# A change to a kernel

A Trainium2 kernel in raw Bass. Each change is traced through the code before it is run; then its result is given, and at the end why.

## The inputs

From the reference program:

~~~python
D_MODEL = 1024
BATCH = 1
SEQ = 512
DEPTH = 1
SSM_WIDTH = 512
SSM_GROUP = 16
SSM_GROUPS = SSM_WIDTH // SSM_GROUP
SSM_STATE = 64
DT_MIN = 0.001
DT_MAX = 0.1
N_HEADS = 8
N_KV_HEADS = 2
HEAD_DIM = 64
Q_PER_KV = N_HEADS // N_KV_HEADS
ATTN_WIDTH = N_HEADS * HEAD_DIM
KV_WIDTH = N_KV_HEADS * HEAD_DIM
WINDOW = 128
BLOCK = 128
SPLITS = (SSM_WIDTH,
          SSM_WIDTH + ATTN_WIDTH,
          SSM_WIDTH + ATTN_WIDTH + KV_WIDTH,
          SSM_WIDTH + ATTN_WIDTH + 2 * KV_WIDTH,
          SSM_WIDTH + ATTN_WIDTH + 2 * KV_WIDTH + D_MODEL)
IN_COLS = SSM_WIDTH + ATTN_WIDTH + 2 * KV_WIDTH + 2 * D_MODEL
N_GROUPS = 4
EXPERTS_PER_GROUP = 4
N_EXPERTS = N_GROUPS * EXPERTS_PER_GROUP
TOP_K = 2
D_EXPERT = 256
EPS = 1e-6
NEG = -1e30
kernel_name = "hybrid_s5_swa_sink_hmoe"
~~~

The reference program's inputs, by name, type and shape:

~~~text
x: float32 [1, 512, 1024]
norm_mix: float32 [1, 1024]
w_in: float32 [1, 1024, 3328]
ssm_lam_re: float32 [1, 32, 64]
ssm_lam_im: float32 [1, 32, 64]
ssm_log_dt: float32 [1, 32]
ssm_b_re: float32 [1, 32, 64, 16]
ssm_b_im: float32 [1, 32, 64, 16]
ssm_c_re: float32 [1, 32, 16, 64]
ssm_c_im: float32 [1, 32, 16, 64]
ssm_d: float32 [1, 512]
w_ssm_glu_val: float32 [1, 512, 1024]
w_ssm_glu_gate: float32 [1, 512, 1024]
q_norm: float32 [1, 64]
k_norm: float32 [1, 64]
attn_sinks: float32 [1, 8]
w_attn_up: float32 [1, 512, 1024]
w_out: float32 [1, 1024, 1024]
norm_ffn: float32 [1, 1024]
w_coarse: float32 [1, 1024, 4]
w_fine: float32 [1, 1024, 16]
w_expert_up: float32 [1, 16, 1024, 512]
w_expert_down: float32 [1, 16, 256, 1024]
~~~

## The kernel

This version passes the check below. Parts that the changes do not touch are left out, as marked.

~~~python
import math
from contextlib import ExitStack
import concourse.bass as bass
from concourse import mybir
F32 = mybir.dt.float32
F32R = mybir.dt.float32r
I32 = mybir.dt.int32
U32 = mybir.dt.uint32
ALU = mybir.AluOpType
ACT = mybir.ActivationFunctionType
AX_X = mybir.AxisListType.X
P = 128
# ... lines 13 to 19 left out
def hybrid_layer(nc, x, norm_mix, w_in, lam_re, lam_im, log_dt, b_re, b_im, c_re, c_im, d_skip,
                 w_glu_val, w_glu_gate, q_norm, k_norm, sinks, w_attn_up, w_out, norm_ffn,
                 w_coarse, w_fine, w_up, w_down, out):
    SEQ, D = x.shape[1], x.shape[2]
    DC = D // P
    TT = SEQ // P
    SSM_W = d_skip.shape[1]
    CT_ = SSM_W // P
    GROUPS, STATE = lam_re.shape[1], lam_re.shape[2]
    GCH = b_re.shape[3]
    ST = GROUPS * STATE // P
    SPC = ST // CT_
    SUB = 4
    CH = SEQ // SUB
    TCH = 2 * GCH
    HEADS, HD = sinks.shape[1], q_norm.shape[1]
    KVH = 2
    QPK = HEADS // KVH
    AW = HEADS * HD
    KW = KVH * HD
    NG = w_coarse.shape[2]
    NE = w_fine.shape[2]
    EPG = NE // NG
    DE = w_down.shape[2]
    UP_N = 2 * DE
    CAP = P
    MORE = SEQ // CAP - 1
    LISTS = [0, 2, NE // 2, NE]
    NQ = 2 * KVH * QPK // 2
    assert CH == P and TCH * SUB == P and SPC * TCH == P and HD * 2 == P and UP_N == 512
    h2_rows = nc.dram_tensor("h2_rows", [SEQ, D], F32, kind="Internal").ap()
    y_rows = nc.dram_tensor("y_rows", [NE * CAP, D], F32, kind="Internal").ap()
    y_all = nc.dram_tensor("y_all", [NE * SEQ, D], F32, kind="Internal").ap()
    with ExitStack() as ctx:
        def sb(name, shape, dt=F32):
            return ctx.enter_context(nc.sbuf_tensor(name, shape, dt))
        def sem(name):
            return ctx.enter_context(nc.semaphore(name))
        SLOT = DC * 512
        DOWN = 2 * D
# ... lines 60 to 66 stand in the diff
        arenas = [sb("arena_front", [P, n_front]), sb("arena_back", [P, sum(sizes.values()) - n_front])]
        at, off = {}, 0
        for name, n in sizes.items():
            at[name] = off
            off += n
        def part(name, start, size, /, **dims):
            o = at[name] + start
            v = arenas[0][:, o:o + size] if name in front else arenas[1][:, o - n_front:o - n_front + size]
            if dims:
                v = v.rearrange("row (%s) -> row %s" % (" ".join(dims), " ".join(dims)),
                                **{k: d for k, d in list(dims.items())[1:]})
            return v
        def rounded(name, where, start, shape):
            return nc.alloc_sbuf_tensor_at(name, shape, F32R, offset=arena_at + 4 * (at[where] + start))
        raw = [part("raw", s * PIECE, PIECE) for s in range(2)]
        places = [("pair", 0), ("pair", 2 * PIECE), ("ht", 0), ("ht", 2 * PIECE)]
        split = rounded("split", "pair", 0, [P, 2, 2, 2, PIECE])
# ... lines 84 to 86 left out
        h_high = rounded("h_high", "ht", 0, [P, DC, SEQ])
        h_low = rounded("h_low", "ht", SLOT, [P, DC, SEQ])
        m_high = rounded("m_high", "gs", 0, [P, DC, SEQ])
        m_low = rounded("m_low", "ga", 0, [P, DC, SEQ])
        down = [part("ssm", s * DOWN, DOWN, k=2, n=D) for s in range(2)]
        up_high = [rounded(f"up_high{s}", "gs", s * SLOT, [P, SLOT]) for s in range(2)]
        down_high = [rounded(f"down_high{s}", "ssm", (2 + s) * DOWN, [P, DOWN]) for s in range(2)]
        down_low = [rounded(f"down_low{s}", "ssm", s * DOWN, [P, DOWN]) for s in range(2)]
        x_in = part("gs", 0, SLOT, t=TT, d=D)
        xn = part("ga", 0, SLOT, t=TT, d=D)
        mix_gain = part("qy", 0, D)
        ffn_gain = part("kt", 0, D)
        x2 = part("uz", 0, SLOT, t=TT, d=D)
        ts_gate = part("gs", 0, SLOT, m=DC, t=SEQ)
        ta_gate = part("ga", 0, SLOT, m=DC, t=SEQ)
        uT = part("uz", 0, CT_ * 512, c=CT_, j=SUB, n=CH)
        zT = part("uz", 0, CT_ * 512, c=CT_, t=SEQ)
        qT = part("qy", 0, 4 * 512, h=4, t=SEQ)
        u4 = part("u4", 0, ST * CH, s=ST, n=CH)
        qk_raw = [part("att", 256 * i, 256, h=4, d=HD) for i in range(2)]
        qk_sq = [part("att", 512 + 256 * i, 256, h=4, d=HD) for i in range(2)]
        qk_nrm = [part("att", 1024 + 256 * i, 256, h=4, d=HD) for i in range(4)]
        v_tok = part("v", 0, TT * KW, t=TT, n=KW)
        kT = part("kt", 0, KVH * SEQ, g=KVH, t=SEQ)
        probs = [part("att", 1024 * i, 1024, h=QPK, k=2 * P) for i in range(2)]
        pT = part("att", 2048, 1024, f=2, h=QPK, q=P)
        def R(i):
            return part("att", i * P, P)[0:ST, :]
        o = 0
        ssm = {}
        for name, n in [("Bre", 512), ("Bim", 512), ("Cre", 512), ("Cim", 512), ("CL", 2 * SPC * (SUB + 1) * TCH), ("toep", 512), ("Ec", 512), ("Es", 512),
                        ("w1T", 1024), ("w1", 1024)] + [(f"t{i}", 512) for i in range(4)] + [("Sre", 512), ("Sim", 512)]:
            ssm[name] = (o, n)
            o += n
        def spart(name, start=0, size=None, /, **dims):
            return part("ssm", ssm[name][0] + start, size or ssm[name][1], **dims)
        Bre, Bim = (spart(n, s=ST, c=TCH) for n in ("Bre", "Bim"))
        Cre, Cim = (spart(n, s=ST, c=TCH) for n in ("Cre", "Cim"))
        NCL = SPC * (SUB + 1) * TCH
        CLre, CLim = (spart("CL", f * NCL, NCL, s=SPC, j=SUB + 1, c=TCH) for f in range(2))
        toep = spart("toep", q=SPC, n=SUB * TCH)
        Ec, Es = spart("Ec", q=SPC, n=CH), spart("Es", q=SPC, n=CH)
        w1T = spart("w1T", f=2, q=SPC, n=P)
        w1 = spart("w1", f=2, q=SPC, i=SUB, c=TCH)
        tb = [spart(f"t{i}", q=SPC, n=CH) for i in range(4)]
        Sre, Sim = spart("Sre", q=SPC, n=CH), spart("Sim", q=SPC, n=CH)
        xg = [part("raw", D * i, D) for i in range(2)]
# ... lines 134 to 139 stand in the diff
        actT = part("att", 1280 + 2 * D, 256, k=2, n=P)
# ... lines 141 to 147 stand in the diff
        ones = sb("ones", [P, P])
        slot_no = sb("slot_no", [P, CAP])
        neg_dist = sb("neg_dist", [P, 2 * P])
        tok_id = sb("tok_id", [P, TT])
        e_no = sb("e_no", [P, NE])
        e_rev = sb("e_rev", [P, NE])
        par_i = sb("par_i", [P, 1], I32)
        par = sb("par", [P, 3])
        half_col = sb("half_col", [P, 16])
        halfpi = sb("halfpi", [P, 1])
        d_col = sb("d_col", [P, CT_])
        qg = sb("qg", [P, 3])
        sink = sb("sink", [P, HEADS])
        ssq = sb("ssq", [P, 2 * TT])
        rstd = sb("rstd", [P, 2 * TT])
        qss = sb("qss", [P, 3 * TT, 4])
        qrs = sb("qrs", [P, 3 * TT, 4])
        ldt = sb("ldt", [ST, 2, 2])
        prm = sb("prm", [P, 7, ST])
        b_raw = spart("Sre", 0, 512, f=2, s=ST, h=GCH)
        c_raw = spart("Sim", 0, 512, f=2, c=CT_, p=STATE)
        c_exp = part("ga", 0, 1024, f=2, c=CT_, g=2, p=STATE)
# ... lines 170 to 176 stand in the diff
        rt = part("att", 0, 12 * TT * NE, f=12, t=TT, e=NE)
        lg = part("att", 768, TT * (NG + NE), t=TT, n=NG + NE)
        rs_ = sb("rs_", [P, 16, TT])
        tg = rounded("tg", "att", 1024, [P, NE, TT, 4])
        pos = sb("pos", [P, NE, TT])
        cnt = sb("cnt", [P, NE])
        flag_f = sb("flag_f", [P, 1])
        flag = sb("flag", [1, 1], I32)
        idx_all = sb("idx_all", [P, NE], U32)
        gate_all = sb("gate_all", [P, NE])
        idx = sb("idx", [P, 2], U32)
        gate = sb("gate", [P, 1])
        dest = sb("dest", [P, 2, TT], U32)
# ... lines 190 to 193 left out
        sc = [bank("sc0"), bank("sc1")]
# ... lines 195 to 207 left out
        sq_done = sem("sq_done")
        var_done = sem("var_done")
        rstd_done = sem("rstd_done")
# ... lines 211 to 224 left out
        rot_done, pow_ready = sem("rot_done"), sem("pow_ready")
        e_done = sem("e_done")
        w1_done, w1T_done, cl_done, toep_done = (sem(n) for n in ("w1_done", "w1T_done", "cl_done", "toep_done"))
        bu_full, bu_read, S_done = sem("bu_full"), sem("bu_read"), sem("S_done")
        y_full, y_evac, z_full, yv_done = (sem(n) for n in ("y_full", "y_evac", "z_full", "yv_done"))
# ... lines 230 to 236 stand in the diff
        dve_chain, act_chain, pool_chain = sem("dve_chain"), sem("act_chain"), sem("pool_chain")
        pick_done, idx_full, idx_done = (sem(n) for n in ("pick_done", "idx_full", "idx_done"))
        gathered = [sem("gathered0"), sem("gathered1")]
        y_stored = [sem("y_stored0"), sem("y_stored1")]
# ... lines 241 to 261 left out
        for i in range(2 * DC + 1):
# ... lines 263 to 268 left out
            if i % 2 == 1:
                tp_order += [("pt", i // 2, f) for f in range(2 if i // 2 >= KVH else 1)]
# ... lines 271 to 277 left out
        G0 = KV0 + 2 * KW
        pieces = [("in", 0), ("in", 256), ("in", KV0), ("in", SSM_W), ("in", SSM_W + 256)] + \
                 [("in", G0 + 256 * i) for i in range(DC)] + [("merge", P * m) for m in range(DC)] + \
                 [("out", 256 * i) for i in range(D // 256)]
        NP = len(pieces)
        P_U, P_QKV, P_G, P_M, P_OUT = 0, 2, 5, 5 + DC, 5 + 2 * DC
        NOUT = NP - P_OUT
# ... lines 285 to 288 left out
        ring = [part(name, o, SLOT) for name, o in (places[split_place(P_OUT + e)] for e in range(4))]
        up_low = [rounded(f"up_low{e}", *places[split_place(P_OUT + e)], [P, SLOT]) for e in range(4)]
        def piece_size(n):
            return 3 * 512 if pieces[n][0] == "merge" else PIECE
        def piece_used(eng, n):
# ... lines 294 to 301 left out
            else:
                eng.wait_ge(pj_full, n_pj + NOUT * (TT - 1) + (n - P_OUT) // 2 * 2 + 2)
# ... lines 304 to 310 left out
        def split_high(n):
# ... lines 312 to 317 left out
            nc.scalar.activation(w_high[split_place(n)][:, 0:z], raw[n % 2][:, 0:z], ACT.Copy).then_inc(high_done, 1)
# ... lines 319 to 338 left out
        def bc(v, shape):
            return v.broadcast_to(shape)
# ... lines 341 to 343 left out
        def _(sp):
            for t in range(TT):
                sp.dma_start(x_in[:, t, :], x[0, t * P:(t + 1) * P, :]).then_inc(x_loaded[t], 16)
            def load_piece(n):
                kind, c0 = pieces[n]
# ... lines 349 to 351 left out
                if kind == "merge":
                    v = raw[n % 2][:, 0:1536].rearrange("p (f k n) -> p f k n", f=3, k=4)
                    for f, w in enumerate((w_glu_gate, w_glu_val, w_attn_up)):
                        sp.dma_start(v[:, f], w[0, :, c0:c0 + P].rearrange("(k p) n -> p k n", p=P)).then_inc(done, 16)
                else:
                    w = w_in if kind == "in" else w_out
                    sp.dma_start(raw[n % 2].rearrange("p (k n) -> p k n", k=DC),
                                 w[0, :, c0:c0 + 256].rearrange("(k p) n -> p k n", p=P)).then_inc(done, 16)
# ... lines 360 to 372 left out
            sp.dma_start(rw[:, :, 0:NG], w_coarse[0].rearrange("(k p) n -> p k n", p=P)).then_inc(small_loaded, 16)
            sp.dma_start(rw[:, :, NG:NG + NE], w_fine[0].rearrange("(k p) n -> p k n", p=P)).then_inc(small_loaded, 16)
# ... lines 375 to 381 left out
            for n in range(4, NP):
                if n == P_OUT:
                    sp.wait_ge(zy_low, 4)
                    sp.dma_start(ffn_gain, norm_ffn[0:1, :].broadcast_to([P, D])).then_inc(ffn_gain_loaded, 16)
                    sp.dma_start(x2[:, :, :], x[0].rearrange("(t p) d -> p t d", p=P)).then_inc(x_again, 16)
# ... lines 387 to 389 left out
            for e in range(4):
                piece_used(sp, P_OUT + e)
                if e == 1:
                    sp.wait_ge(h2_stored[TT - 1], 16)
# ... lines 394 to 416 left out
            for t in range(TT):
                sp.wait_ge(sum_done, t + 1)
                sp.dma_start(out[0, t * P:(t + 1) * P, :], x2[:, t, :]).then_inc(out_stored, 16)
# ... lines 420 to 422 left out
            for t in range(TT):
                sp.wait_ge(h2_stored[t], 16)
        @block.gpsimd
        def _(g):
            n_pool = [0]
            def link(ins):
                n_pool[0] += 1
                ins.then_inc(pool_chain, 1)
                g.wait_ge(pool_chain, n_pool[0])
# ... lines 432 to 461 left out
            def rotations(c):
                s0 = slice(c * SPC, (c + 1) * SPC)
# ... lines 464 to 470 left out
                while m < CH // 2:
                    er, ei = Ec[:, :, m:m + 1], Es[:, :, m:m + 1]
                    tq = et[:, :, :, 0:1]
# ... lines 474 to 480 left out
                    er, ei = (bc(v[:, :, m:m + 1], [P, SPC, w]) for v in (Ec, Es))
                    ar, ai = Ec[:, :, 1:m], Es[:, :, 1:m]
                    tq = et[:, :, :, 0:w]
# ... lines 484 to 499 left out
            for t in range(TT):
                inverse_root(rstd[:, TT + t:TT + t + 1], ssq[:, TT + t:TT + t + 1], 1, var_done, TT + t + 1, rstd_done)
            def gather(e2, e, n_free):
                if n_free is not None:
                    g.wait_ge(xt_full, n_free)
                g.tensor_copy(idx[:, e2:e2 + 1], idx_all[:, bass.ds(e, 1)]).then_inc(idx_taken, 1)
                g.wait_ge(idx_taken, e + 1)
                g.sem_inc(gather_turn, 1)
                g.indirect_dma_start(xg[e2], None, h2_rows,
                                     bass.IndirectOffsetOnAxis(idx[:, e2:e2 + 1], 0)).then_inc(gathered[e2], 16)
# ... lines 510 to 513 left out
            def low_down(e2, e):
                g.wait_ge(down_high_done, e + 1)
                g.tensor_tensor(down_low[e2][:], down[e2].rearrange("p k n -> p (k n)"), down_high[e2][:].bitcast(F32), ALU.subtract
                                ).then_inc(down_low_done, 1)
            for t in range(TT):
                g.wait_ge(h2_stored[t], 16)
            g.wait_ge(idx_done, 1)
            gather(0, 0, None)
            gather(1, 1, None)
            g.wait_ge(idx_done, 2)
# ... lines 524 to 534 stand in the diff
                for t in range(TT):
                    for k in range(2):
                        g.indirect_dma_start(gath[2 * t + k], None, rows,
                                             bass.IndirectOffsetOnAxis(dest[:, k, t:t + 1], 0)).then_inc(rows_back[t], 16)
            g.wait_ge(flag_done, 1)
            over = g.value_load(flag[0:1, 0:1], min_val=0, max_val=1)
            with g.If(over > 0):
                with g.Fori(0, MORE * NE) as b:
                    g.wait_ge(o_idx, b + 1)
                    g.sem_inc(gather_turn, 1)
                    g.indirect_dma_start(xg[0], None, h2_rows,
# ... lines 546 to 549 left out
                g.dma_start(y_all[0:NE * CAP, :], y_rows).then_inc(o_copy, 16)
# ... lines 551 to 558 left out
        def _(act):
# ... lines 560 to 562 left out
            act.dma_start(mix_gain, norm_mix[0:1, :].broadcast_to([P, D])).then_inc(mix_gain_loaded, 16)
# ... lines 564 to 567 left out
            act.activation(R(6), R(2), ACT.Exp, scale=float(SUB)).then_inc(prm_act, 1)
            for t in range(TT):
                act.wait_ge(x_loaded[t], 16)
                act.activation(xn[:, t, :], x_in[:, t, :], ACT.Square, accum_out=ssq[:, t:t + 1]).then_inc(sq_done, 1)
# ... lines 572 to 574 left out
            act.activation(R(8), R(9), ACT.Sin, scale=-1.0, bias=halfpi[0:ST, :]).then_inc(prm_act, 1)
            for n in range(2 * TT):
# ... lines 577 to 579 left out
                act.activation(h_high[:, 4 * f:4 * f + 4, t * P:(t + 1) * P], tp[b][:].rearrange("p (k n) -> p k n", k=4),
                               ACT.Copy).then_inc(h_high_done, 1)
# ... lines 582 to 584 left out
            for c in range(CT_):
                n, b, _ = uses(pj_order, ("u", c))
                act.wait_ge(pj_full, n + 1)
                act.activation(uT[:, c].rearrange("p j n -> p n j"), pj[b][:].rearrange("p (n j) -> p n j", j=SUB),
                               ACT.Copy).then_inc(pj_free[b], 1)
# ... lines 590 to 593 left out
            for j in range(3 * TT):
                n, b, _ = uses(pj_order, ("qkv", j))
                W = KW if j < TT else 2 * KW
# ... lines 597 to 600 left out
                if j < TT:
                    act.activation(v_tok[:, j, :], pj[b][:, KW:2 * KW], ACT.Copy).then_inc(v_done, 1)
                act.activation(qk_raw[j % 2][:, 0:W // HD, :], pj[b][:, 0:W], ACT.Copy).then_inc(pj_free[b], 1)
                if j % TT == 0:
                    split_high(P_QKV + 1 + j // TT)
            def high_zy(n, ready, count):
                act.wait_ge(ready, count)
                dst, src = zy_parts(h_high)[n]
                act.activation(dst, src, ACT.Copy).then_inc(zy_high, 1)
            for i in range(2 * DC + 1):
                if i < 2 * DC:
# ... lines 612 to 614 left out
                    act.activation(dst, pj[b][:], ACT.Tanh, scale=0.5).then_inc(pj_free[b], 1)
# ... lines 616 to 621 left out
                if i % 4 == 0 and i < 2 * DC:
# ... lines 623 to 625 left out
                    for f in range(2):
                        n, b, _ = uses(tp_order, ("w", c, f))
                        act.wait_ge(tp_full, n + 1)
                        act.activation(w1T[:, f], tp[b][:], ACT.Copy).then_inc(tp_free[b], 1)
# ... lines 630 to 644 left out
                if i % 2 == 0 and i >= 2:
# ... lines 646 to 648 left out
                    blk, kv = a // KVH, a % KVH
                    act.activation(qT[:, 2 * kv:2 * kv + 2, blk * P:(blk + 1) * P],
                                   pj[b][:, 0:2 * P].rearrange("p (h q) -> p h q", h=2), ACT.Copy).then_inc(pj_free[b], 1)
# ... lines 652 to 655 left out
                if i % 2 == 0 and i < 2 * DC:
                    a = i // 2
                    W = 2 * P if a >= KVH else P
# ... lines 659 to 664 left out
                if i % 2 == 0 and i < 2 * DC:
                    a = i // 2
                    W = 2 * P if a >= KVH else P
                    act.wait_ge(sum_ready, a + 1)
                    for h in range(QPK):
                        act.activation(probs[a % 2][:, h, 0:W], probs[a % 2][:, h, 0:W], ACT.Copy,
                                       scale=smx[:, a % 2, 5, h:h + 1]).then_inc(p_done, 1)
                if i % 4 == 0 and i >= 4:
# ... lines 673 to 676 left out
                    act.activation(tb[2], tb[2], ACT.Tanh, scale=GELU_IN).then_inc(z_th, 1)
                if i % 2 == 1:
# ... lines 679 to 681 left out
                    for f in range(2 if a >= KVH else 1):
                        n, b, _ = uses(tp_order, ("pt", a, f))
                        act.wait_ge(tp_full, n + 1)
                        act.activation(pT[:, f], tp[b][:], ACT.Copy).then_inc(tp_free[b], 1)
                        act.wait_ge(tp_free[b], uses(tp_order, ("pt", a, f))[2] + 1)
                        act.sem_inc(pT_done, 1)
                if i % 4 == 3:
                    c = i // 4
                    act.wait_ge(y_full, c + 1)
                    act.activation(tb[0], mb[0][:], ACT.Copy).then_inc(y_evac, 1)
                    if c == CT_ - 1:
                        high_zy(1, av_done, NQ - KVH)
            high_zy(3, z_done, CT_)
            def merged_high(m):
                act.wait_ge(merged_done, m + 1)
                act.activation(m_high[:, m, :], merge_tmp(m)[:, 1, :], ACT.Copy).then_inc(m_high_done, 1)
            for m in range(DC):
# ... lines 699 to 702 left out
                act.activation(merge_tmp(m)[:, 0, :], merge_banks(m)[0][:], ACT.Tanh, scale=0.25).then_inc(mg_act, 1)
                if m:
                    merged_high(m - 1)
            merged_high(DC - 1)
            for n in range(P_OUT + 1, NP):
                split_high(n)
# ... lines 709 to 719 stand in the diff
                    if not (isinstance(e, int) and e < 2):
                        act.wait_ge(up_full, e - 1)
                act.activation(up_high[e4 % 2][:, half(h)], ring[e4][:, half(h)], ACT.Copy).then_inc(up_high_done, 1)
            def high_down(e4, e, rnd):
                act.wait_ge(down_loaded[e4 % 2], rnd * 32 + (e4 // 2 * 16 + 16))
                if not (isinstance(e, int) and e < 2):
                    act.wait_ge(dn_full, e - 1)
                act.activation(down_high[e4 % 2][:], down[e4 % 2].rearrange("p k n -> p (k n)"), ACT.Copy).then_inc(down_high_done, 1)
            def high_rows(e4, e):
                for f in range(2):
                    act.wait_ge(xt_full, e * 2 + (f + 1))
                    act.activation(xt_high[e4 % 2][:, 4 * f:4 * f + 4, :], tp[f][:].rearrange("p (k n) -> p k n", k=4),
                                   ACT.Copy).then_inc(xt_high_done, 1)
            def high_act(e4, e):
                act.wait_ge(at_full, e + 1)
                act.activation(at_high[e4 % 2][:], sc[1][:, 0:2 * P].rearrange("p (k n) -> p k n", k=2), ACT.Copy).then_inc(at_high_done, 1)
            def rows_out(e4, e, n_store):
# ... lines 737 to 740 left out
                for h in range(2):
                    act.activation(y_out[b][:, h * 512:(h + 1) * 512], mb[h][:], ACT.Copy,
                                   scale=gate_all[:, bass.ds(e, 1)]).then_inc(y_scaled, 1)
                act.wait_ge(y_scaled, (e + 1) * 2)
                act.dma_start(y_rows[bass.ds(e * CAP, CAP), :], y_out[b]).then_inc(y_stored[b], 16)
            def step(r, e, rnd, before=True, two_before=True, last=False):
                n4, nrnd = (r + 1) % 4, (rnd if r < 3 else rnd + 1)
                if not last:
                    high_up(n4, e + 1, nrnd, 0)
                if two_before:
                    n_store = None if isinstance(e, int) and e < 4 else rnd * 32 + (r // 2 * 16 - 16)
                    rows_out((r + 2) % 4, e - 2, n_store)
                if not last:
                    high_up(n4, e + 1, nrnd, 1)
                act.wait_ge(up_full, e + 1)
                act.activation(th_e[r % 2], pj[r % 2][:, 0:DE], ACT.Tanh, scale=0.5).then_inc(th_done, 1)
                if before:
                    high_act((r + 3) % 4, e - 1)
                if not last:
                    high_rows(n4, e + 1)
                high_down(r, e, rnd)
# ... lines 762 to 764 left out
            act.activation(rt[:, 0, :, 0:NG], rt[:, 0, :, 0:NG], ACT.Exp).then_inc(r_act, 1)
# ... lines 766 to 768 left out
            for e in range(4):
                step(e, e, 0, before=e >= 1, two_before=e >= 2)
            with act.Fori(0, NE // 4 - 2) as i:
                for r in range(4):
                    step(r, i * 4 + (r + 4), i + 1)
            for e in range(NE - 4, NE):
                step(e % 4, e, e // 4, last=e == NE - 1)
# ... lines 776 to 780 left out
            with act.If(over > 0):
                for b in range(2):
                    act.wait_ge(y_stored[b], 8 * NE)
                with act.Fori(0, MORE) as j:
                    with act.Fori(0, NE) as e:
                        act.wait_ge(o_up, j * NE + e + 1)
                        act.activation(th_e[0], pj[0][:, 0:DE], ACT.Tanh, scale=0.5).then_inc(o_th, 1)
                        act.wait_ge(o_at, j * NE + e + 1)
                        act.activation(actT, sc[1][:, 0:2 * P].rearrange("p (k n) -> p k n", k=2), ACT.Copy).then_inc(o_atd, 1)
                        act.wait_ge(o_dn, j * NE + e + 2)
                        for h in range(2):
                            act.activation(y_out[0][:, h * 512:(h + 1) * 512], mb[h][:], ACT.Copy,
                                           scale=gate[:, 0:1]).then_inc(o_y, 1)
                        act.wait_ge(o_y, (j * NE + e + 1) * 2)
                        act.dma_start(y_all[bass.ds((j + 1) * (NE * CAP) + e * CAP, CAP), :], y_out[0]).then_inc(o_st, 16)
                        act.wait_ge(o_st, (j * NE + e + 1) * 16)
        @block.vector
        def _(v):
            n_dve = [0]
            def mark(ins):
                n_dve[0] += 1
                ins.then_inc(dve_chain, 1)
            def settle():
                v.wait_ge(dve_chain, n_dve[0])
            def link(ins):
                mark(ins)
                settle()
            tt, ts, stt = v.tensor_tensor, v.tensor_scalar, v.scalar_tensor_tensor
            def scale_tile(t):
# ... lines 810 to 826 stand in the diff
                for f in range(2):
                    v.wait_ge(tp_full, n_tp + 2 * t + f + 1)
                    v.tensor_copy(xgT[t % 2][:, 4 * f:4 * f + 4, :], tp[f][:].rearrange("p (k n) -> p k n", k=4)
                                  ).then_inc(h2T_done, 1)
            def mean_var(dst, n):
                ts(dst, dst, 1.0 / n, EPS, ALU.mult, ALU.add).then_inc(var_done, 1)
            v.wait_ge(rows_loaded, 16 * 3)
            v.wait_ge(prm_act, 1)
            dt_bc = bc(ldt[:, 1, :].rearrange("s (g o) -> s g o", o=1), [ST, 2, STATE])
# ... lines 836 to 838 left out
            link(ts(R(10), R(3), 1.0 / (2 * math.pi), MAGIC, ALU.mult, ALU.add))
            link(ts(R(10), R(10), MAGIC, None, ALU.subtract))
            link(stt(R(4), R(10), -TWO_PI_HIGH, R(3), ALU.mult, ALU.add))
            link(stt(R(4), R(10), -TWO_PI_LOW, R(4), ALU.mult, ALU.add))
            link(ts(R(4), R(4), 3.1415925, -3.1415925, ALU.min, ALU.max))
            link(ts(R(9), R(4), -1.0, None, ALU.mult))
# ... lines 845 to 853 left out
            for t in range(TT + 2):
                if t < TT:
                    v.wait_ge(sq_done, t + 1)
                    mean_var(ssq[:, t:t + 1], D)
# ... lines 858 to 869 left out
            settle()
            link(ts(R(17), R(13), 1.0, None, ALU.subtract))
# ... lines 872 to 875 left out
            settle()
            mark(tt(R(18), R(18), R(19), ALU.add))
            mark(tt(R(20), R(20), R(21), ALU.subtract))
            settle()
# ... lines 880 to 885 left out
            link(ts(par_i[:], par_i[:], GCH, None, ALU.bitwise_and))
            link(ts(par[:, 0:1], par_i[:], 0.0, None, ALU.is_gt))
            link(ts(par[:, 1:2], par[:, 0:1], -1.0, 1.0, ALU.mult, ALU.add))
            for f in range(2):
                for gl in range(2):
                    mark(ts(c_exp[:, f, :, gl, :], c_raw[:, f], par[:, 1 - gl:2 - gl], (1.0, -1.0)[f], ALU.mult, ALU.mult))
# ... lines 892 to 948 left out
            def qk_variance(j):
# ... lines 950 to 954 left out
                ts(qss[:, j, :], qss[:, j, :], 1.0 / HD, EPS, ALU.mult, ALU.add).then_inc(qk_var, 1)
# ... lines 956 to 968 left out
            def qk_turned(j):
# ... lines 970 to 975 left out
                else:
                    h0 = 2 * (j // TT - 1)
                    ts(qT[:, h0:h0 + 2, t * P:(t + 1) * P], src, qg[:, 2:3], None, ALU.mult).then_inc(tp_free[b], 1)
# ... lines 979 to 1011 left out
            def score_max(a):
# ... lines 1013 to 1016 left out
                if a >= 2:
                    v.wait_ge(tp_full, uses(tp_order, ("pt", a - 2, 1 if (a - 2) >= KVH else 0))[0] + 1)
# ... lines 1019 to 1030 left out
                ts(st(1), st(0), -1.0, None, ALU.mult).then_inc(m_ready, 1)
# ... lines 1032 to 1076 left out
            def gelu(c):
# ... lines 1078 to 1080 left out
                stt(f1, uc, d_col[:, c:c + 1], mb[1][:], ALU.mult, ALU.add).then_inc(yv_done, 1)
# ... lines 1082 to 1090 left out
                v.wait_ge(u4_loaded, 16 * SUB * SPC)
# ... lines 1092 to 1124 left out
            def merged_low(m):
                v.wait_ge(m_high_done, m + 1)
                mark(tt(m_low[:, m, :], merge_tmp(m)[:, 1, :], m_high[:, m, :].bitcast(F32), ALU.subtract))
                settle()
                v.sem_inc(m_low_done, 1)
            v.wait_ge(gates_done, 2 * DC)
            for m in range(DC):
# ... lines 1132 to 1136 left out
                mark(stt(t3[:, 1, :], t3[:, 0, :], 1.0, V[:], ALU.add, ALU.mult))
                mark(stt(t3[:, 2, :], ta_gate[:, m, :], 1.0, A[:], ALU.add, ALU.mult))
                settle()
                v.sem_inc(mg_free, 1)
                link(stt(t3[:, 1, :], ts_gate[:, m, :], 1.0, t3[:, 1, :], ALU.add, ALU.mult))
                stt(t3[:, 1, :], t3[:, 1, :], 0.25, t3[:, 2, :], ALU.mult, ALU.add).then_inc(merged_done, 1)
# ... lines 1143 to 1146 left out
            for t in range(TT):
                if t:
                    norm2(t - 1)
                for p_ in range(NOUT):
                    n = NOUT * t + p_
                    if t == 0 and p_ + 1 < NOUT:
                        split_low(v, P_OUT + p_ + 1)
                    xs = x2[:, t, p_ * 256:(p_ + 1) * 256]
# ... lines 1155 to 1157 left out
                    else:
                        v.wait_ge(pj_full, n_pj + NOUT * t + p_ // 2 * 2 + 2)
                        got = pj[p_ // 2][:, (1 - p_ % 2) * 256:(2 - p_ % 2) * 256]
                    stt(xs, got, 0.5, xs, ALU.mult, ALU.add).then_inc(x2_done, 1)
                    if t and p_ == NOUT // 2 - 1:
                        norm2_turned(t - 1)
# ... lines 1164 to 1170 stand in the diff
            rev = lambda n: bc(e_rev[:, NE - n:NE].rearrange("p (o n) -> p o n", o=1), [P, TT, n])
            def first_max(dst, src, top, n):
                link(tt(r(11, n), src, bc(col(top), [P, TT, n]), ALU.is_equal))
                link(tt(r(11, n), r(11, n), rev(n), ALU.mult))
                link(v.tensor_reduce(s_(15), r(11, n), AX_X, ALU.max))
                link(tt(dst, r(11, n), bc(col(15), [P, TT, n]), ALU.is_equal))
            coarse, fine = lg[:, :, 0:NG], lg[:, :, NG:NG + NE]
            link(v.tensor_reduce(s_(0), coarse, AX_X, ALU.max))
            tt(r(0, NG), coarse, bc(col(0), [P, TT, NG]), ALU.subtract).then_inc(r_dve, 1)
            v.wait_ge(const_ready, 10)
            first_max(r(1, NG), coarse, 0, NG)
            link(ts(r(1, NG), r(1, NG), HIDE, -HIDE, ALU.mult, ALU.add))
            link(tt(r(2).rearrange("p t (g e) -> p t g e", g=NG), fine.rearrange("p t (g e) -> p t g e", g=NG),
                    bc(r(1, NG).rearrange("p t (g o) -> p t g o", o=1), [P, TT, NG, EPG]), ALU.add))
            link(v.tensor_reduce(s_(1), r(2), AX_X, ALU.max))
            first_max(r(3), r(2), 1, NE)
            link(stt(r(4), r(3), -3 * HIDE, r(2), ALU.mult, ALU.add))
# ... lines 1188 to 1197 left out
            link(v.tensor_reduce(s_(3), r(0, NG), AX_X, ALU.add))
            link(v.reciprocal(s_(4), s_(3)))
            v.wait_ge(r_act, 2)
            link(ts(s_(7), s_(6), 1.0, None, ALU.add))
# ... lines 1202 to 1204 left out
            link(tt(r(8), r(3), bc(col(9), [P, TT, NE]), ALU.mult))
            link(tt(r(9), r(5), bc(col(10), [P, TT, NE]), ALU.mult))
            ev = lambda w: w.rearrange("p t e -> p e t")
            link(tt(r(8), r(8), r(9), ALU.add))
            for n in (0, 3):
                mark(v.tensor_copy(tg[:, :, :, n], bc(tok_id[:, :].rearrange("p (o t) -> p o t", o=1), [P, NE, TT])))
            link(v.tensor_copy(tg[:, :, :, 1], ev(r(8))))
            mark(tt(tg[:, :, :, 2], ev(r(8)), tg[:, :, :, 1].bitcast(F32), ALU.subtract))
            settle()
            v.wait_ge(lg_full, TT + 1)
            link(v.tensor_copy(r(10), sc[0][:, 0:TT * NE].rearrange("p (t e) -> p t e", t=TT)))
            link(ts(r(7), r(6), -float(4 * SEQ), float(4 * SEQ), ALU.mult, ALU.add))
            tt(pos[:].rearrange("p e t -> p t e"), r(10), r(7), ALU.add).then_inc(route_done, 1)
            v.wait_ge(route_done, 1)
            def fill_lists(k):
                lo, hi = LISTS[k], LISTS[k + 1]
                for e in range(lo, hi):
                    if e >= 2:
                        v.wait_ge(idx_full, e - 1)
                    tt(pick[e % 2], bc(slot_no[:].rearrange("p (o n) -> p o n", o=1), [P, TT, CAP]),
                       bc(pos[:, e, :].rearrange("p (t o) -> p t o", o=1), [P, TT, CAP]), ALU.is_equal).then_inc(pick_done, 1)
                v.wait_ge(idx_full, hi)
                c0 = 128 + 64 * (k // 2)
                got = sc[k % 2][:, c0:c0 + 4 * (hi - lo)].rearrange("p (e n) -> p e n", n=4)
                v.tensor_copy(idx_all[:, lo:hi], got[:, :, 0])
                v.tensor_reduce(gate_all[:, lo:hi], got[:, :, 1:3], AX_X, ALU.add).then_inc(idx_done, 1)
            fill_lists(0)
            fill_lists(1)
            v.wait_ge(lg_full, TT + 2)
            link(v.tensor_reduce(flag_f[:], mb[0][:, 0:NE], AX_X, ALU.max))
            v.tensor_scalar(flag[0:1, 0:1], flag_f[0:1, 0:1], float(CAP), None, ALU.is_gt).then_inc(flag_done, 1)
# ... lines 1236 to 1245 left out
            def low_act(e4, e):
                v.wait_ge(at_high_done, e + 1)
                tt(at_low[e4 % 2][:], sc[1][:, 0:2 * P].rearrange("p (k n) -> p k n", k=2), at_high[e4 % 2][:].bitcast(F32),
                   ALU.subtract).then_inc(at_done, 1)
            def swiglu(e4, e):
                b = e4 % 2
                v.wait_ge(th_done, e + 1)
                stt(a1_e[b], th_e[b], 1.0, pj[b][:, 0:DE], ALU.add, ALU.mult).then_inc(act_done, 1)
                v.wait_ge(act_done, e * 2 + 1)
                stt(act_e[b], a1_e[b], 0.5, pj[b][:, DE:UP_N], ALU.mult, ALU.mult).then_inc(act_done, 1)
            def step(r, e, before=True, last=False):
                n4 = (r + 1) % 4
                if not last:
                    low_up(n4, e + 1, 0)
                swiglu(r, e)
                if before:
                    low_act((r + 3) % 4, e - 1)
                if not last:
                    low_rows(n4, e + 1)
# ... lines 1265 to 1272 stand in the diff
                link(tt(r(9), r(oh), r(10), ALU.mult))
                link(v.tensor_reduce(s_(12), r(9), AX_X, ALU.add))
                link(stt(s_(11), s_(11), float(CAP), s_(12), ALU.mult, ALU.add))
                for j in range(1, MORE + 1):
# ... lines 1277 to 1284 stand in the diff
            for e in range(NE - 4, NE):
                step(e % 4, e, last=e == NE - 1)
            low_act(3, NE - 1)
            over = v.value_load(flag[0:1, 0:1], min_val=0, max_val=1)
            with v.If(over > 0):
                for b in range(2):
                    v.wait_ge(y_stored[b], 8 * NE)
                with v.Fori(0, MORE) as j:
                    ts(pos[:], pos[:], float(-CAP), None, ALU.add).then_inc(o_pos, 1)
                    v.wait_ge(o_pos, j + 1)
                    v.sem_inc(gather_turn, 1)
                    with v.Fori(0, NE) as e:
                        tt(pick[0], bc(slot_no[:].rearrange("p (o n) -> p o n", o=1), [P, TT, CAP]),
                           bc(pos[:, bass.ds(e, 1), :].rearrange("p e (t o) -> p (e t) o", o=1), [P, TT, CAP]),
                           ALU.is_equal).then_inc(o_pick, 1)
                        v.wait_ge(o_idxf, j * NE + e + 1)
                        v.tensor_copy(idx[:, 0:1], sc[0][:, 128:129])
                        v.tensor_reduce(gate[:, 0:1], sc[0][:, 129:131], AX_X, ALU.add).then_inc(o_idx, 1)
# ... lines 1303 to 1307 left out
                        stt(a1_e[0], th_e[0], 1.0, pj[0][:, 0:DE], ALU.add, ALU.mult).then_inc(o_act, 1)
                        v.wait_ge(o_act, (j * NE + e) * 2 + 1)
                        stt(act_e[0], a1_e[0], 0.5, pj[0][:, DE:UP_N], ALU.mult, ALU.mult).then_inc(o_act, 1)
                        v.wait_ge(o_st, (j * NE + e + 1) * 16)
            for t in range(TT):
                v.wait_ge(rows_back[t], 32)
                for k in range(2):
                    ins = tt(x2[:, t, :], x2[:, t, :], gath[2 * t + k], ALU.add)
# ... lines 1316 to 1320 left out
        def _(pe):
# ... lines 1322 to 1334 left out
            def product(dst, terms, first=True, last=True):
                for i, ((sh, sl), (mh, ml)) in enumerate(terms):
                    pe.matmul(dst, sh, mh, start=first and i == 0, stop=False)
# ... lines 1338 to 1347 left out
            for c in range(CT_):
# ... lines 1349 to 1352 left out
                c0 = c % 2 * P
# ... lines 1354 to 1436 left out
            def chunk_inputs(c):
                pe.wait_ge(w1T_done, 2 * (c + 1))
                pe.wait_ge(u4_loaded, 16 * SUB * SPC)
# ... lines 1440 to 1464 left out
            for i in range(2 * DC + 1):
                if i < 2 * DC:
# ... lines 1467 to 1470 left out
                    c0 = i % 2 * P
# ... lines 1472 to 1505 left out
            def turn_norm2(t):
                pe.wait_ge(n2_done, t + 1)
                if t:
                    pe.wait_ge(h2T_done, 2 * t)
# ... lines 1510 to 1512 left out
                for f in range(2):
                    for k in range(4):
                        ins = pe.transpose(tp[f][:, k * P:(k + 1) * P], xg[t % 2][:, (4 * f + k) * P:(4 * f + k + 1) * P], ident[:])
                    ins.then_inc(tp_full, 1)
            def router(t):
                pe.wait_ge(h2T_done, 2 * (t + 1))
                for k in range(DC):
                    ins = pe.matmul(sc[0][:, t * (NG + NE):(t + 1) * (NG + NE)], xgT[t % 2][:, k, :], rw[:, k, :],
                                    start=k == 0, stop=k == DC - 1)
                ins.then_inc(lg_full, 1)
            for t in range(TT):
                for p_ in range(NOUT):
# ... lines 1525 to 1527 left out
                    n = NOUT * t + p_
                    tok = slice(t * P, (t + 1) * P)
                    if t == 0:
                        if n >= 2:
                            pe.wait_ge(x2_done, n - 1)
# ... lines 1533 to 1538 left out
                    elif p_ % 2 == 0:
                        pe.wait_ge(x2_done, n - 1 if n == NOUT else n - 2)
# ... lines 1541 to 1543 left out
                    if t and p_ == NOUT // 2 - 1:
                        turn_norm2(t - 1)
                    if t and p_ == NOUT - 1:
# ... lines 1547 to 1552 left out
            pe.matmul(sc[0][:, 0:TT * NE], before[:], flat(6), start=True, stop=False)
            pe.matmul(sc[0][:, 0:TT * NE], ones[:], flat(7), start=False, stop=True).then_inc(lg_full, 1)
            pe.matmul(mb[0][:, 0:NE], ones[:], cnt[:], start=True, stop=True).then_inc(lg_full, 1)
            pe.wait_ge(route_done, 1)
            def place_lists(lo, hi):
                for e in range(lo, hi):
                    place_list(e)
            def place_list(e):
                k = sum(e >= lo for lo in LISTS[1:])
                c0 = 128 + 64 * (k // 2) + 4 * (e - LISTS[k])
                pe.wait_ge(pick_done, e + 1)
                for t in range(TT):
                    ins = pe.matmul(sc[k % 2][:, c0:c0 + 4], pick[e % 2][:, t, :], tg[:, e, t, :], start=t == 0, stop=t == TT - 1)
                ins.then_inc(idx_full, 1)
            def turn_rows(e4, e, n_rows):
                pe.wait_ge(gathered[e4 % 2], n_rows)
                for f in range(2):
                    if not (isinstance(e, int) and e == 0):
                        pe.wait_ge(xt_done, e * 2 + (f - 1))
                    for k in range(4):
                        ins = pe.transpose(tp[f][:, k * P:(k + 1) * P], xg[e4 % 2][:, (4 * f + k) * P:(4 * f + k + 1) * P], ident[:])
# ... lines 1574 to 1590 left out
            def turn_act(n4, e):
# ... lines 1592 to 1595 left out
                for k in range(2):
                    ins = pe.transpose(sc[1][:, k * P:(k + 1) * P], act_e[e4 % 2][:, k * P:(k + 1) * P], ident[:])
# ... lines 1598 to 1608 left out
            def step(e4, e, rnd, first=False, lists=False, last=False):
                up(e4, e)
                if lists:
                    pe.wait_ge(idx_done, 2)
                    place_lists(LISTS[2], NE)
                if not first:
                    turn_act(e4, e - 1)
                if not last:
                    n4 = (e4 + 1) % 4
                    turn_rows(n4, e + 1, (rnd if e4 < 3 else rnd + 1) * 32 + (16 * (n4 // 2) + 16))
                if not first:
                    p4 = (e4 + 3) % 4
                    down_(p4, e - 1)
# ... lines 1622 to 1628 stand in the diff
            for e in range(NE - 4, NE):
                step(e % 4, e, e // 4, last=e == NE - 1)
            turn_act(0, NE - 1)
            down_(3, NE - 1)
            pe.wait_ge(dn_full, NE)
# ... lines 1634 to 1636 left out
            with pe.If(over > 0):
                w = ring[0].rearrange("p (k n) -> p k n", k=DC)
                with pe.Fori(0, MORE) as j:
                    with pe.Fori(0, NE) as e:
                        b = j * NE + e
                        pe.wait_ge(o_pick, b + 1)
                        for t in range(TT):
                            ins = pe.matmul(sc[0][:, 128:132], pick[0][:, t, :],
                                            tg[:, bass.ds(e, 1), t, :].rearrange("p e n -> p (e n)"), start=t == 0, stop=t == TT - 1)
                        ins.then_inc(o_idxf, 1)
                        pe.wait_ge(o_gath, (b + 1) * 16)
                        for k in range(DC):
                            ins = pe.transpose(tp[k // 4][:, (k % 4) * P:(k % 4 + 1) * P], xg[0][:, k * P:(k + 1) * P], ident[:])
# ... lines 1650 to 1656 left out
                        for k in range(2):
                            ins = pe.transpose(sc[1][:, k * P:(k + 1) * P], act_e[0][:, k * P:(k + 1) * P], ident[:])
# ... lines 1659 to 1686 left out
~~~

## The check

Each version is built for the chip and then run in the instruction-level simulator with its race detector on. The run must end, and the outputs must be finite and agree with the reference within bounds. A version can fail by a data race, a semaphore race, a deadlock, NaN or inf, wrong values, a read of memory that it has not written, or a refusal by the build. The simulator fills memory that was never written with NaN and refuses most reads of bytes that still belong to an earlier tile.

## Change 1, to the kernel above

~~~diff
--- before.py
+++ after.py
@@ -60,7 +60,7 @@
         SSM_FLOATS = 2 * 512 + 2 * 512 + 2 * SPC * (SUB + 1) * TCH + 512 + 2 * 512 + 2 * 512 + 2 * 512 + 6 * 512
         PIECE = DC * 256
         sizes = dict(raw=2 * PIECE, pair=4 * PIECE, ht=2 * SLOT, uz=CT_ * 512, qy=4 * 512, gs=SLOT, ga=SLOT, u4=ST * CH,
-                     att=3 * 1024, v=TT * KW, kt=KVH * SEQ, ssm=max(SSM_FLOATS, 4 * DOWN + 6 * 256))
+                     att=3 * 1024, v=TT * KW, kt=KVH * SEQ, rot=4 * SPC * CH // 2, ssm=max(SSM_FLOATS, 4 * DOWN + 6 * 256))
         arena_at = (nc.sbuf_base + 31) // 32 * 32
         front = ("raw", "pair", "ht")
         n_front = sum(sizes[name] for name in front)
@@ -134,6 +134,7 @@
         xgT = [part("raw", 2 * D + D * i, D, k=DC, n=P) for i in range(2)]
         xt_high = [rounded("xt_high0", "raw", 2 * D, [P, DC, P]), rounded("xt_high1", "u4", 0, [P, DC, P])]
         xt_low = [rounded("xt_low0", "raw", 3 * D, [P, DC, P]), rounded("xt_low1", "u4", D, [P, DC, P])]
+        h2 = [part("u4", D * i, D) for i in range(2)]
         y_out = [part("att", 1280 + D * i, D) for i in range(2)]
         at_high = [rounded(f"at_high{i}", "att", 1280 + 2 * D + 512 * i, [P, 2, P]) for i in range(2)]
         at_low = [rounded(f"at_low{i}", "att", 1280 + 2 * D + 512 * i + 256, [P, 2, P]) for i in range(2)]
@@ -141,7 +142,7 @@
         th_e = [part("ssm", 4 * DOWN + 256 * i, 256) for i in range(2)]
         a1_e = [part("ssm", 4 * DOWN + 512 + 256 * i, 256) for i in range(2)]
         act_e = [part("ssm", 4 * DOWN + 1024 + 256 * i, 256) for i in range(2)]
-        pick = [rounded(f"pick{i}", "att", 1280 + 512 * i, [P, TT, CAP])[:] for i in range(2)]
+        pick = [rounded(f"pick{i}", "rot", 512 * i, [P, TT, CAP])[:] for i in range(2)]
         gath = [part("pair", D * i, D) for i in range(2 * TT)]
         ident = sb("ident", [P, P])
         before = sb("before", [P, P])
@@ -170,7 +171,7 @@
         pw = sb("pw", [P, 2, SUB + 1, ST])
         e1 = sb("e1", [P, 2, 3, ST])
         sc_t = sb("sc_t", [P, 6, ST])
-        et = sb("et", [P, 4, SPC, CH // 2])
+        et = part("rot", 0, 4 * SPC * CH // 2, f=4, s=SPC, n=CH // 2)
         small_t = sb("small_t", [P, 4, SPC, TCH])
         smx = sb("smx", [P, 2, 6, QPK])
         rw = sb("rw", [P, DC, NG + NE])
@@ -230,7 +231,7 @@
         z_sq, z_arg, z_th, z_done = (sem(n) for n in ("z_sq", "z_arg", "z_th", "z_done"))
         mg_full, mg_act, mg_free, merged_done = (sem(n) for n in ("mg_full", "mg_act", "mg_free", "merged_done"))
         x2_done = sem("x2_done")
-        n2_done, h2T_done, lg_full = (sem(n) for n in ("n2_done", "h2T_done", "lg_full"))
+        n2_done, h2_scaled, h2T_done, lg_full = (sem(n) for n in ("n2_done", "h2_scaled", "h2T_done", "lg_full"))
         h2_stored = [sem(f"h2_stored{t}") for t in range(TT)]
         r_dve, r_act, r_pe = sem("r_dve"), sem("r_act"), sem("r_pe")
         route_done, flag_done = sem("route_done"), sem("flag_done")
@@ -524,11 +525,14 @@
             gather(0, 2, 2)
             gather(1, 3, 4)
             low_down(0, 0)
+            for e in range(4, NE // 2):
+                gather(e % 2, e, 2 * (e - 1))
+                low_down((e - 3) % 2, e - 3)
             g.wait_ge(idx_done, 3)
-            with g.Fori(0, NE // 2 - 2) as i:
+            with g.Fori(0, NE // 4) as i:
                 for r in range(2):
-                    gather(r, i * 2 + (r + 4), i * 4 + 2 * (r + 3))
-                    low_down(1 - r, i * 2 + (r + 1))
+                    gather(r, i * 2 + (r + 8), i * 4 + 2 * (r + 7))
+                    low_down(1 - r, i * 2 + (r + 5))
             for e in range(NE - 3, NE):
                 low_down(e % 2, e)
             def rows_of_tokens(rows):
@@ -709,11 +713,13 @@
             for t in range(TT):
                 act.wait_ge(x2_done, NOUT * (t + 1))
                 act.activation(part("att", t % 2 * D, D), x2[:, t, :], ACT.Square, accum_out=ssq[:, TT + t:TT + t + 1]).then_inc(sq_done, 1)
-                if t:
-                    act.wait_ge(n2_done, t)
-                    act.dma_start(h2_rows[(t - 1) * P:t * P, :], xg[(t - 1) % 2]).then_inc(h2_stored[t - 1], 16)
-            act.wait_ge(n2_done, TT)
-            act.dma_start(h2_rows[(TT - 1) * P:, :], xg[(TT - 1) % 2]).then_inc(h2_stored[TT - 1], 16)
+                if t >= 2:
+                    act.wait_ge(h2_stored[t - 2], 16)
+                act.wait_ge(n2_done, t + 1)
+                act.wait_ge(rstd_done, TT + t + 1)
+                act.activation(h2[t % 2], xg[t % 2], ACT.Copy, scale=rstd[:, TT + t:TT + t + 1]).then_inc(h2_scaled, 1)
+                act.wait_ge(h2_scaled, t + 1)
+                act.dma_start(h2_rows[t * P:(t + 1) * P, :], h2[t % 2]).then_inc(h2_stored[t], 16)
             def high_up(e4, e, rnd, h):
                 if h == 0:
                     act.wait_ge(ring_loaded[e4], rnd * 16 + 16)
@@ -810,17 +816,17 @@
                 v.wait_ge(rstd_done, t + 1)
                 stt(xn[:, t, :], x_in[:, t, :], rstd[:, t:t + 1], mix_gain, ALU.mult, ALU.mult).then_inc(xn_done, 1)
             def norm2(t):
-                v.wait_ge(sq_done, TT + t + 1)
-                mean_var(ssq[:, TT + t:TT + t + 1], D)
-                v.wait_ge(rstd_done, TT + t + 1)
                 if t == 0:
                     v.wait_ge(ffn_gain_loaded, 16)
                     for n in range(NP - 2, NP):
                         low_ready(v, n)
                 if t >= 2:
-                    v.wait_ge(h2_stored[t - 2], 16)
+                    v.wait_ge(h2_scaled, t - 1)
                     v.wait_ge(tp_full, n_tp + 2 * (t - 1))
-                stt(xg[t % 2], x2[:, t, :], rstd[:, TT + t:TT + t + 1], ffn_gain, ALU.mult, ALU.mult).then_inc(n2_done, 1)
+                v.wait_ge(x2_done, NOUT * (t + 1))
+                tt(xg[t % 2], x2[:, t, :], ffn_gain, ALU.mult).then_inc(n2_done, 1)
+                v.wait_ge(sq_done, TT + t + 1)
+                mean_var(ssq[:, TT + t:TT + t + 1], D)
             def norm2_turned(t):
                 if t >= 2:
                     v.wait_ge(lg_full, t - 1)
@@ -1164,7 +1170,10 @@
             norm2(TT - 1)
             norm2_turned(TT - 1)
             v.wait_ge(lg_full, TT)
-            link(v.tensor_copy(lg[:], sc[0][:, 0:TT * (NG + NE)].rearrange("p (t n) -> p t n", t=TT)))
+            v.wait_ge(rstd_done, 2 * TT)
+            for t in range(TT):
+                mark(ts(lg[:, t, :], sc[0][:, t * (NG + NE):(t + 1) * (NG + NE)], rstd[:, TT + t:TT + t + 1], None, ALU.mult))
+            settle()
             r = lambda i, n=NE: rt[:, i, :, 0:n]
             s_ = lambda i: rs_[:, i, :]
             col = lambda i: s_(i).rearrange("p (t o) -> p t o", o=1)
@@ -1265,8 +1274,10 @@
                     low_up(n4, e + 1, 1)
             low_rows(0, 0)
             step(0, 0, before=False)
+            step(1, 1)
+            step(2, 2)
             fill_lists(2)
-            step(1, 1)
+            step(3, 3)
             for k, oh in enumerate((3, 5)):
                 link(tt(r(8), r(oh), bc(e_no[:].rearrange("p (o n) -> p o n", o=1), [P, TT, NE]), ALU.mult))
                 link(v.tensor_reduce(s_(11), r(8), AX_X, ALU.add))
@@ -1277,8 +1288,6 @@
                     link(ts(s_(13), s_(12), float(j * CAP), float((NE - 1) * CAP), ALU.is_ge, ALU.mult))
                     link(tt(s_(11), s_(11), s_(13), ALU.add))
                 link(v.tensor_copy(dest[:, k, :], s_(11)))
-            for e in range(2, 4):
-                step(e, e)
             with v.Fori(0, NE // 4 - 2) as i:
                 for r_ in range(4):
                     step(r_, i * 4 + (r_ + 4))
@@ -1622,7 +1631,7 @@
             place_lists(0, LISTS[2])
             turn_rows(0, 0, 16)
             for e in range(4):
-                step(e, e, 0, first=e == 0, lists=e == 1)
+                step(e, e, 0, first=e == 0, lists=e == 3)
             with pe.Fori(0, NE // 4 - 2) as i:
                 for r in range(4):
                     step(r, i * 4 + (r + 4), i + 1)
~~~

### Trace

1. The hunks, in order.
 - `sizes`: adds `rot`, 4·4·128//2 = 1024 floats, between `kt` and `ssm`.
 - `h2`: two 1024-float views on `u4`, the bytes of `xt_high[1]` and `xt_low[1]`.
 - `pick`: moves from `att`+1280 to `rot`.
 - `et`: moves from its own tensor to `rot`.
 - Semaphores: adds `h2_scaled`.
 - Pool: gathers 4..7 become static, before `idx_done` 3; the Fori shrinks to 4 trips.
 - Activation: scales `xg` into `h2` and stores that.
 - `norm2`: multiplies by the gain only; the variance follows the product.
 - Logits: `lg` is now scaled by `rstd`, four instructions.
 - Vector: `fill_lists(2)` goes after `step(2)`, and the `dest` work after `step(3)`.
 - PE: `lists` goes from step 1 to step 3.

2. Layout. `att` is 3072, `v` 512, `kt` 1024, so from `att` the new `rot` starts at 4608. Some views run past `att`: `y_out[1]` ends at 1280+2048 = 3328, and `at_low[1]` at 3328+1024 = 4352. Both stay below 4608. The two picks take 512 floats each, filling `rot` exactly. `et` was [P,4,4,64] = 1024 floats, so the total is unchanged. Its keyword dims f, s, n match `part`. `merge_tmp` is defined in omitted lines.

3. Can a pick write meet a rotation still using `et`? Pool issues the `inverse_root` calls for TT+t after `rotations`. Vector waits `rstd_done, 2 * TT` before `lg`, and the picks come later. Pool cores can run apart, as the Trainium skill's GPSIMD page warns. The helper `link` waits on `pool_chain`, but the bodies using `et` are partly left out. Their results in `Ec` and `Es` are consumed by the state stage, whose output feeds `x2_done`, so the accesses are old by then.

4. First norm trip, t=0. Vector runs `norm2(0)` in iteration 1. It waits for the gain and `low_ready` of pieces 23 and 24, then `x2_done` 4, and writes `xg[0]` over `raw[0]`. The write used to follow `rstd_done`; is Activation still reading `raw[0]` in `split_high(24)`? The low part of a piece subtracts its high part, so it needs `high_done`, and `low_ready` on 24 stands before the write. Its body is omitted, but that call is unchanged.

5. Does the new order cycle? Vector then waits `sq_done` 5. Activation's Square needs only `x2_done` 4. Pool follows with `rstd_done` 5, and Activation, holding `n2_done` 1, scales. For t=2, Activation passes Square at `x2_done` 12, waits `h2_stored[0]`, `n2_done` 3 and `rstd_done` 7. Vector's `norm2(2)` needs `h2_scaled` 1 and `tp_full` n_tp+2, both from t=0. For t=3 the values are `h2_scaled` 2, `n2_done` 4, `rstd_done` 8. Square(3) needs scale(2), which needs nothing of `norm2(3)`. No cycle.

6. Buffer reuse. `xg[t % 2]` has readers PE and Activation; `h2_scaled >= t-1` covers the scale of t-2 and `tp_full` covers its transposes. `h2[t % 2]` is read by the store of t-2, and `h2_stored[t - 2]` is waited before the rewrite. `act.wait_ge(h2_scaled, t + 1)` stands before the DMA, as same-queue issue would not suffice.

7. `u4` ownership. Old readers of `u4` belong to the state stage, before `x2_done`. Later, `xt_high[1]` is written in `high_rows(1, 1)` after `xt_full`, which follows `gathered[1]`, which Pool issued after waiting every `h2_stored[t]`. `xt_low[1]` follows `xt_high_done`. Gather into `xg[0]` is likewise after all scales, and `idx_done` 1 is after the router's transposes.

8. Values. `xg` holds x2·gain. The router output has tokens on partitions, and `ts(lg[:, t, :], ..., rstd[:, TT + t:TT + t + 1], ...)` multiplies by that token's factor. A row factor commutes with the matmul. The stored rows get the same factor through `scale=`. Both scalar operands are [P,1] SBUF columns. `lg` lies at `att` 768..848, overlapping Square(2)'s scratch 0..1024; `norm2(3)` already waited `sq_done` 8. The last wait, `settle()`, covers the four marks.

9. Pool indices. Static e=4: `gather(0, 4, 6)`, `low_down(1, 1)`; e=7: `gather(1, 7, 12)`, `low_down(0, 4)`. Fori i=0, r=0: gather 8 at `xt_full` 14, low_down(1, 5). Middle, i=2, r=0: gather 12 at 22, low_down(1, 9). Last, i=3, r=1: gather 15 at 12+16 = 28, low_down(0, 12). The tail does 13, 14, 15. Each expert occurs once. Lists are [0,2,8,16], so experts 4..7 are covered by the `idx_done` 2 wait; 8 and up wait for 3.

10. Late lists: who waits on whom? Vector's `step(2)` prepares `low_up` and `low_rows` for 3, so PE's `up(3, 3)` can run. `fill_lists(2)` starts with pick 8, waiting `idx_full` 7, reached by the eight early lists. PE then runs `place_list` 8..15 with `pick_done` 9..16, against `idx_full` 7..14. Vector's final wait is `idx_full` 16. PE does not need Vector's `step(3)` until after the lists. PE's preceding `down_(1)` needs `low_act(1)`, in Vector `step(2)`, and the outputs of expert 0, scaled in Activation's step 2. `turn_rows(0, 4)` needs gather 4, which Pool issues at `xt_full` 6, without `idx_done` 3. `down_(2)` needs low_down 2, behind gather 5 at `xt_full` 8, given in PE step 2. It closes.

11. A wait was moved: `pe.wait_ge(idx_done, 2)` used to stand in step 1 before `turn_act(.., 0)`, which writes `sc[1][:, 0:256]`. `fill_lists(1)` reads `sc[1][:, 128:152]`. Can PE overwrite or collide? The transpose of `act_e[0]` consumes `swiglu(0)`, issued on Vector after `fill_lists(1)`. The wait in `turn_act` is in omitted lines, but its data source is `stt(act_e[b], ...).then_inc(act_done, 1)`. The skill's PSUM page calls the Vector queue strict FIFO, and its DVE page says the next op starts after the pipe empties, while warning that this does not make written data visible. Here the hazard is a finished read, not a written result, so that warning does not bite. `fill_lists(0)` on `sc[0]` remains behind the `idx_done` 2 wait before `place_lists`.

12. Operands kept alive longer. `tg` at `att` 1024..1280 is read in PE step 3; `y_out[0]` starts at 1280, and Activation's first `rows_out` in step 2 misses it. Old picks at 1280 would have met `y_out`; the new ones do not. `rt` at 0..768 stays intact for the `dest` work, which now follows `step(3)`. List 2 writes `sc[0]` 192..224 while the steps shown use `sc[1]`, `tp`, `pj` and `mb`. Activation's reads of `gate_all` columns 0 onward are disjoint from columns 8..15 being filled; expert 8's output needs its gather, behind `idx_done` 3.

13. Weighing. No fault was found. The riskiest new access is `turn_act(.., 0)` over `sc[1]` without the direct wait, closed by `act_done` of `swiglu(0)` behind the reads in Vector order. Next is the earlier `xg[0]` write, closed by `low_ready(v, n)`. The forecast is that the version passes, with the omitted bodies as the remaining risk.

Verdict before the run: it passes the check (chance of passing: 86 in 100).

### Result

The version passed the check.

## Why change 1 passed

A near version read memory that it had not written, or went out of bounds:

~~~text
RuntimeError: Attempt to read data for sbuf tensor arena_back (id: 7) accessed memory that's potentially conflicting with
  - pick0_68 (line 80, 
~~~

From that version to this one:

~~~diff
--- before.py
+++ after.py
@@ -61,5 +61,5 @@
         PIECE = DC * 256
         sizes = dict(raw=2 * PIECE, pair=4 * PIECE, ht=2 * SLOT, uz=CT_ * 512, qy=4 * 512, gs=SLOT, ga=SLOT, u4=ST * CH,
-                     att=3 * 1024, v=TT * KW, kt=KVH * SEQ, ssm=max(SSM_FLOATS, 4 * DOWN + 6 * 256))
+                     att=3 * 1024, v=TT * KW, kt=KVH * SEQ, rot=4 * SPC * CH // 2, ssm=max(SSM_FLOATS, 4 * DOWN + 6 * 256))
         arena_at = (nc.sbuf_base + 31) // 32 * 32
         front = ("raw", "pair", "ht")
@@ -143,5 +143,5 @@
         a1_e = [part("ssm", 4 * DOWN + 512 + 256 * i, 256) for i in range(2)]
         act_e = [part("ssm", 4 * DOWN + 1024 + 256 * i, 256) for i in range(2)]
-        pick = [rounded(f"pick{i}", "att", 1280 + 512 * i, [P, TT, CAP])[:] for i in range(4)]
+        pick = [rounded(f"pick{i}", "rot", 512 * i, [P, TT, CAP])[:] for i in range(2)]
         gath = [part("pair", D * i, D) for i in range(2 * TT)]
         ident = sb("ident", [P, P])
@@ -172,5 +172,5 @@
         e1 = sb("e1", [P, 2, 3, ST])
         sc_t = sb("sc_t", [P, 6, ST])
-        et = sb("et", [P, 4, SPC, CH // 2])
+        et = part("rot", 0, 4 * SPC * CH // 2, f=4, s=SPC, n=CH // 2)
         small_t = sb("small_t", [P, 4, SPC, TCH])
         smx = sb("smx", [P, 2, 6, QPK])
@@ -1229,7 +1229,7 @@
                 lo, hi = LISTS[k], LISTS[k + 1]
                 for e in range(lo, hi):
-                    if e >= 4:
-                        v.wait_ge(idx_full, e - 3)
-                    tt(pick[e % 4], bc(slot_no[:].rearrange("p (o n) -> p o n", o=1), [P, TT, CAP]),
+                    if e >= 2:
+                        v.wait_ge(idx_full, e - 1)
+                    tt(pick[e % 2], bc(slot_no[:].rearrange("p (o n) -> p o n", o=1), [P, TT, CAP]),
                        bc(pos[:, e, :].rearrange("p (t o) -> p t o", o=1), [P, TT, CAP]), ALU.is_equal).then_inc(pick_done, 1)
                 v.wait_ge(idx_full, hi)
@@ -1572,5 +1572,5 @@
                 pe.wait_ge(pick_done, e + 1)
                 for t in range(TT):
-                    ins = pe.matmul(sc[k % 2][:, c0:c0 + 4], pick[e % 4][:, t, :], tg[:, e, t, :], start=t == 0, stop=t == TT - 1)
+                    ins = pe.matmul(sc[k % 2][:, c0:c0 + 4], pick[e % 2][:, t, :], tg[:, e, t, :], start=t == 0, stop=t == TT - 1)
                 ins.then_inc(idx_full, 1)
             def turn_rows(e4, e, n_rows):
~~~

The risk lies in when the late lists run. PE now builds lists 8..15 in its step 3, while `down_` of expert 0 is in its step 1, so `rows_out` of expert 0 in Activation's step 2 writes `y_out[0]` before Vector writes pick 8, and nothing that Vector waits for shows its store finished. `y_out[0]` is `att` floats 1280..2304. The near version kept `pick[0]` at 1280..1792, and `8 % 4` is slot 0. Its message has a read of `arena_back` meeting `pick0`. The reader is likely the `act.dma_start` of `y_out[b]` into `y_rows`, because the printed message names no instruction.

The line that prevents this is `rounded(f"pick{i}", "rot", 512 * i, ...)` for two slots. They fill the 1024 floats of `rot`, which otherwise hold only `et`, used by the rotations long before. The SBUF total does not grow, because `et` gives up its own tensor.

In the earlier passing kernel the picks also lay at 1280. There `lists=e == 1` put all lists ahead of `down_` of expert 0 on PE, so its output could not reach `y_out[0]` before the last pick was read. The deciding rule is from the code and the message: two views of the same bytes need an order between their uses when one of them writes, so that a read does not meet bytes that the other view wrote last. Sound operation on a chip is not run.

The trace in hindsight. The forecast was right. Step 12 decided it: "Old picks at 1280 would have met `y_out`; the new ones do not", which is the near version's fault. Step 13 ranked `turn_act` over `sc[1]` as riskiest and left the pick overlap out. Steps 3, 4 and 11 leaned on left-out bodies (the rotations, `low_ready`, the wait in `turn_act`). The simulator pass shows no reported conflict or deadlock there, but does not settle the chip.

To carry over. When work is moved later in a pipelined schedule, list every view that shares bytes with its scratch buffers and check that the old order against those views still holds, or that the scratch has moved to bytes whose other user is finished.
